# A change to a kernel

A Trainium2 kernel in raw Bass. Each change is traced through the code before it is run; then its result is given, and at the end why.

## The inputs

From the reference program:

~~~python
D_MODEL = 1024
BATCH = 1
SEQ = 256
DEPTH = 2
HEAD_DIM = 64
MIX_WIDTH = D_MODEL
MOBA_HEADS = 6
MLSTM_HEADS = 4
SWA_Q_HEADS = 6
SWA_KV_HEADS = 2
MOBA_WIDTH = MOBA_HEADS * HEAD_DIM
MLSTM_WIDTH = MLSTM_HEADS * HEAD_DIM
SWA_Q_WIDTH = SWA_Q_HEADS * HEAD_DIM
SWA_KV_WIDTH = SWA_KV_HEADS * HEAD_DIM
MOBA_BLOCK = 256
MOBA_TOPK = 3
MOBA_Q_CHUNK = 64
MLSTM_CHUNK = 64
CONV_WIDTH = 4
SWA_WINDOW = 128
ROPE_THETA = 10000.0
D_FF = 4 * D_MODEL
NORM_EPS = 1e-6
IN_SPLITS = (MOBA_WIDTH, MOBA_WIDTH, MOBA_WIDTH, SWA_Q_WIDTH, SWA_KV_WIDTH, SWA_KV_WIDTH, 2 * MLSTM_WIDTH, MLSTM_WIDTH, MLSTM_WIDTH, MLSTM_HEADS, MLSTM_HEADS)
IN_WIDTH = sum(IN_SPLITS)
GRID_W = 64
NA_HEADS = 8
NA_HEAD_DIM = 64
NA_WIN_ROWS = 8
NA_WIN_COLS = 16
NA_QCOL_BLOCK = NA_WIN_COLS
NA_KCOL_BLOCK = 2 * NA_WIN_COLS
SW_HEADS = 8
SW_KV_HEADS = 2
SW_HEAD_DIM = 64
SW_WINDOW = 128
SW_BLOCK = 128
REL_BUCKETS = 32
REL_MAX_DIST = 128
D_FF_2 = 2816
N_BRANCHES = 2
EPS = 1e-6
NEG = -1e30
def setup_inputs(seed=0):
    out = dict(first_inputs(seed))
    for name, value in second_inputs(seed + 1).items():
        if name != "x":
            out[name + "_2"] = value
    return out
def setup_inputs(seed=0):
    import zlib
    import numpy as np
    out = dict(_drawn_inputs(seed))
    spreads = {}
    factors = {'conv_b': 4.1,
     'igate_b': 8.0,
     'mlstm_norm': 4.509,
     'moba_q_norm': 8.0,
     'moba_k_norm': 8.0,
     'swa_q_norm': 8.0,
     'swa_k_norm': 8.0,
     'swa_sinks': 3.648,
     'ffn1_norm_2': 4.041,
     'mix_norm_2': 4.414,
     'b_gate_2': 8.0,
     'na_q_norm_2': 8.0,
     'na_k_norm_2': 8.0,
     'na_rpb_2': 8.0,
     'sw_q_norm_2': 8.0,
     'sw_k_norm_2': 8.0,
     'sw_sink_2': 8.0,
     't5_rel_table_2': 8.0,
     'ffn2_norm_2': 4.126}
    for name, (base, spread) in spreads.items():
        noise = np.random.default_rng([zlib.crc32(name.encode()), seed]).standard_normal(out[name].shape)
        drawn = base * np.exp(spread * noise) if base else spread * noise
        out[name] = __import__('jax').numpy.asarray(drawn.astype(out[name].dtype))
    for name, factor in factors.items():
        out[name] = (out[name] * factor).astype(out[name].dtype)
    return out
~~~

## The kernel

This version passes the check below. Parts that the changes do not touch are left out, as marked.

~~~python
from contextlib import ExitStack
import numpy as np
import concourse.bass as bass
from concourse import mybir
from concourse.alu_op_type import AluOpType as ALU
F32 = mybir.dt.float32
F32R = mybir.dt.float32r
ACT = mybir.ActivationFunctionType
X = mybir.AxisListType.X
P = 128
S = 256
T = S // P
D = 1024
DC = D // P
# ... lines 15 to 19 left out
FF1 = 4 * D
MOBA, LSTM, SWA, SWA_KV = 6, 4, 6, 2
# ... lines 22 to 33 left out
NA, SW, SW_KV = 8, 8, 2
NA_ROWS, NA_COLS = 8, 16
RPB_H, RPB_W = 2 * NA_ROWS - 1, 2 * NA_COLS - 1
WINDOW2 = 128
BUCKETS, MAX_DIST = 32, 128
FF2 = 2816
NAW, SWQW, SWKVW = NA * HD, SW * HD, SW_KV * HD
# ... lines 41 to 44 left out
ZVS = ZKS + SWKVW
ZG = ZVS + SWKVW
REL = 2 * S
# ... lines 48 to 51 left out
RAW, RING = 3, 4
PROBS = 4
TAIL = 3
AHEAD = 3
GROUP = 512
C_LN1, C_LN2, C_CONV, C_CONVB, C_IB, C_FB, C1 = 0, 8, 16, 32, 36, 37, 38
# ... lines 58 to 71 left out
OUT_ORDER = [0, 1, 2, 5, 6, 7, 3, 4]
def plan1():
    plan = []
# ... lines 75 to 81 left out
    plan = []
# ... lines 83 to 96 left out
PLAN1, PLAN2 = plan1(), plan2()
SLABS1, SLABS2 = len(PLAN1) // 2, len(PLAN2) // 2
USES1 = [len(range(s, SLABS1, RAW)) for s in range(RAW)]
USES2 = [len(range(s, SLABS2, RAW)) for s in range(RAW)]
class Book:
    def __init__(self):
        self.unit = 0
        self.made = 0
        self.fills = {}
        self.release = {}
        self.turns = 0
        self.marks = {}
    def fill(self, bank, released_by=None):
        n = self.fills[bank] = self.fills.get(bank, 0) + 1
        before = self.release.get(bank)
# ... lines 112 to 114 left out
        self.marks[name] = self.marks.get(name, 0) + n
        return self.marks[name]
def build(nc, a, out):
    ctx = ExitStack()
    with ctx:
# ... lines 120 to 126 left out
        def sem(name):
            return ctx.enter_context(nc.semaphore(name))
        x = sb("x_res", [P, T, D])
        work = sb("work", [P, 2048])
        a_hi = sb("a_hi", [P, DC, S], F32R)
        a_lo = sb("a_lo", [P, DC, S], F32R)
# ... lines 133 to 136 left out
        h_hi = sb("h_hi", [P, FF1 // P, S], F32R)
        h_lo = sb("h_lo", [P, FF1 // P, S], F32R)
# ... lines 139 to 142 left out
        ident = sb("ident", [P, P])
# ... lines 144 to 150 left out
        pcol = sb("pcol", [P, C1])
# ... lines 152 to 184 left out
        z2 = over("z2", [P, T, IN2])
# ... lines 186 to 215 left out
        acc = [ctx.enter_context(nc.psum_tensor(f"acc{i}", [P, GROUP], F32)) for i in range(4)]
        sc = [ctx.enter_context(nc.psum_tensor(f"sc{i}", [P, GROUP], F32)) for i in range(2)]
        tp = [ctx.enter_context(nc.psum_tensor(f"tp{i}", [P, GROUP], F32)) for i in range(2)]
        const_in = sem("const_in")
        x_in = sem("x_in")
        t5_dram = nc.dram_tensor("t5_by_distance", [SW, REL], F32).ap()
# ... lines 222 to 249 left out
        tp_full = [s["tp_full0"], s["tp_full1"]]
# ... lines 251 to 253 left out
        def wait(eng, what):
            if what is not None:
                eng.wait_ge(what[0], what[1])
# ... lines 257 to 259 left out
        def act_split(act, b, l, plan, slabs1, uses, to):
            while b.made < min(to, len(plan)):
                u = b.made
                name, chunks, c0, w = plan[u]
                n = len(chunks) * w
                j, slot = u // 2, (u // 2) % RAW
                if u % 2 == 0:
                    base = slabs1[slot]
                    act.wait_ge(slab_in[slot], (l * uses[slot] + base + j // RAW + 1) * 16)
                if u >= RING:
                    act.wait_ge(s["units_used"], u - RING + 1)
                nc.scalar.activation(w_hi[u % RING][:, 0:n], raw[slot][:, (u % 2) * HALF:(u % 2) * HALF + n],
                                     ACT.Copy).then_inc(s["unit_hi"], 1)
                b.made += 1
        def dve_split(dve, b, plan, to):
            while b.made < min(to, len(plan)):
                u = b.made
                name, chunks, c0, w = plan[u]
                n = len(chunks) * w
                slot = (u // 2) % RAW
                dve.wait_ge(s["unit_hi"], u + 1)
                nc.vector.tensor_tensor(w_lo[u % RING][:, 0:n], raw[slot][:, (u % 2) * HALF:(u % 2) * HALF + n],
                                        w_hi[u % RING][:, 0:n].bitcast(F32), ALU.subtract).then_inc(s["unit_lo"], 1)
                b.made += 1
                if u % 2:
                    dve.wait_ge(s["unit_lo"], u + 1)
                    dve.sem_inc(slab_free, 1)
        def products(b, plan, u, hi, lo, banks, first, last, shift, only=None):
            name, chunks, c0, w = plan[u]
            cols = min(w, GROUP)
            for i, c in enumerate(chunks):
                for t in range(T):
                    for n in range(w // cols):
# ... lines 293 to 300 left out
                        nc.tensor.matmul(o_, xh, wl, start=False, stop=False)
                        mm = nc.tensor.matmul(o_, xl, wh, start=False, stop=last and i == len(chunks) - 1)
# ... lines 303 to 309 stand in the diff
            to = [acc[i] for i in banks]
            tail = min(TAIL if len(banks) == 4 else 1, n_units)
            for n in range(n_units):
                if need is not None:
                    wait(pe, need(n))
                pe.wait_ge(s["unit_lo"], b.unit + n + 1)
                if n < n_units - tail:
                    products(b, plan, b.unit + n, hi, lo, to, n == 0, False, shift).then_inc(s["units_used"], 1)
            if tail == 1:
# ... lines 319 to 324 stand in the diff
                            mm.then_inc(s["units_used"], 1)
            b.unit += n_units
            for i in banks[:-1]:
                b.mark(f"acc_full{i}")
        def stream_done(b, banks, n_units):
            b.unit += n_units
            return [(acc_full[i], b.mark(f"acc_full{i}")) for i in banks[:-1]] + [(s["units_used"], b.unit)]
        def turn_fills(b):
            for f in range(DC // 2):
                b.turns += 1
                q = b.mark("tp") - 1
                bank = q % 2
# ... lines 337 to 371 stand in the diff
                ins = nc.scalar.activation(work[:, t * D:(t + 1) * D], x[:, t, :], ACT.Square,
# ... lines 373 to 375 left out
        def dve_norm(dve, b):
            n = b.mark("norm")
            dve.wait_ge(s["ssx_ready"], n)
            nc.vector.tensor_scalar(ms2[:, :], ss2[:, :], 1.0 / D, EPS, ALU.mult, ALU.add).then_inc(s["msx_ready"], 1)
# ... lines 380 to 382 left out
        def pool_norm(pool, b):
            n = b.mark("norm")
# ... lines 385 to 399 stand in the diff
        def layer_end(eng, name, b):
# ... lines 401 to 410 left out
        def _(sp):
# ... lines 412 to 440 left out
            with sp.Fori(0, DEPTH) as l:
                with sp.Fori(0, whole) as i:
                    for k in range(RAW):
                        src = a["slabs2"][bass.ds(l * SLABS2 + i * RAW + k, 1)].rearrange("o p n -> (o p) n")
                        sp.wait_ge(slab_free, l * SLABS2 + i * RAW + (done + k + 1 - RAW))
                        sp.dma_start(raw[k][:, :], src).then_inc(slab_in[k], 16)
                for k in range(SLABS2 - RAW * whole):
                    src = a["slabs2"][bass.ds(l * SLABS2 + (RAW * whole + k), 1)].rearrange("o p n -> (o p) n")
                    sp.wait_ge(slab_free, l * SLABS2 + (done + RAW * whole + k + 1 - RAW))
                    sp.dma_start(raw[k][:, :], src).then_inc(slab_in[k], 16)
                sp.wait_ge(slab_free, l * SLABS2 + (done + SLABS2))
                sp.sem_inc(streamed, 1)
# ... lines 453 to 467 stand in the diff
                for f in range(2):
                    bank, n, before = conv_fill(b)
                    wait(pe, before)
# ... lines 471 to 475 left out
                    mm.then_inc(tp_full[bank], 1)
# ... lines 477 to 506 left out
            def chunk_ready(n):
                if n == lstm_first:
                    pe.wait_ge(s["y_ready"], 1)
                    wait(pe, before)
                    for i in range(2):
                        for t in range(T):
                            mm = nc.tensor.transpose(tp[bank][:, i * S + t * P:i * S + (t + 1) * P],
# ... lines 514 to 529 stand in the diff
            pe_stream(pe, b, PLAN1, FF1 // P, h_hi, h_lo, range(4), released_x(b),
                      lambda n: (s["hid_lo"], n // 2 + 1) if n % 2 == 0 else None)
            b.mark("x_new", 4)
            pe.wait_ge(s["units_used"], b.unit)
# ... lines 534 to 579 left out
        HEADS1 = []
# ... lines 581 to 588 left out
        HEADS2 = []
# ... lines 590 to 653 left out
            def turn(i):
                bank, k, before = fills[i]["tp"]
                pe.wait_ge(s["prob_ready"], i + 1)
                wait(pe, before)
                blocks = 4 if full else 3
                src = prob[i % PROBS]
                for j in range(blocks):
                    frm = (j % 2) * 2 + j // 2 if full else j
                    mm = nc.tensor.transpose(tp[bank][:, j * P:(j + 1) * P], src[:, frm * P:(frm + 1) * P],
                                             ident[:, :])
                mm.then_inc(tp_full[bank], 1)
# ... lines 665 to 771 left out
        def act_heads(act, b, heads, split):
            fills = head_fills(b, heads)
            full = heads is HEADS2
            n = len(heads)
            tiles = [slice(0, S), slice(S, 2 * S)] if full else [slice(0, P), slice(P, 3 * P)]
            used = 2 * S if full else 3 * P
            probT = probT2 if full else probT1
            def exps(i):
                h, p = heads[i], i % PROBS
                if h["kind"] == "lstm":
                    act.wait_ge(s["d_seen"], h["h"] + 1)
                    for t in range(T):
                        m = gcol[:, t, 0, h["h"]:h["h"] + 1]
                        ins = nc.scalar.activation(prob[p][:, tiles[t]], prob[p][:, tiles[t]], ACT.Exp, bias=m,
                                                   scale=-1.0)
                    ins.then_inc(s["exp_done"], 1)
                    return
                soft = sum(g["kind"] != "lstm" for g in heads[:i + 1])
                act.wait_ge(s["score_seen"], soft)
                if h["sink"] is not None:
                    sk = sinks(heads)[:, h["sink"]:h["sink"] + 1]
                    nc.scalar.activation(esink[:, p, :], nmx[:, p, :], ACT.Exp, bias=sk)
                for t in range(T):
                    ins = nc.scalar.activation(prob[p][:, tiles[t]], prob[p][:, tiles[t]], ACT.Exp, scale=-1.0,
                                               bias=nmx[:, p, t:t + 1], accum_out=esum[:, p, t:t + 1])
                ins.then_inc(s["exp_done"], 1)
            def copy(i):
                bank, k, _ = fills[i]["tp"]
                act.wait_ge(tp_full[bank], k)
                nc.scalar.copy(probT[:, (i % 2) * GROUP:(i % 2) * GROUP + used], tp[bank][:, 0:used]).then_inc(s["probT_ready"], 1)
            def pair(i):
                h = heads[i]
                if h["kind"] == "lstm" or h["half"] == 0:
                    return
                bank, k, _ = fills[i]["o"]
                act.wait_ge(acc_full[bank], k)
                nc.scalar.activation(a_hi[:, h["chunk"], :], acc[bank][:, 0:S], ACT.Copy).then_inc(s["pair_hi"], 1)
            for i in range(n + 5):
                if n <= i < n + RING:
                    split(b.unit + i - n + 1)
                if i < n:
                    exps(i)
                if 3 <= i < n + 3:
                    copy(i - 3)
                if i >= 5:
                    pair(i - 5)
# ... lines 818 to 834 left out
        def act_layer1(act, l):
            b = Book()
# ... lines 837 to 846 stand in the diff
                if g == CONV_AFTER + 1:
                    for f in range(2):
                        bank, k, _ = conv_fill(b)
                        act.wait_ge(tp_full[bank], k)
# ... lines 851 to 857 stand in the diff
                for t in range(T):
                    wait(act, full[t])
                    nc.scalar.activation(z1[:, t, c0:c0 + w], acc[2 * (g % 2) + t][:, 0:w], ACT.Identity,
                                         scale=rstd[:, t:t + 1]).then_inc(s["z_act"], 1)
# ... lines 862 to 870 left out
            for f in range(5):
                bank, k, _ = heads_fill(b)
                act.wait_ge(tp_full[bank], k)
                copy_heads(hT1, kz1, f, 3, tp[bank], 2).then_inc(s["heads_t"], 1)
# ... lines 875 to 879 left out
            ins.then_inc(s["silu_conv"], 1)
# ... lines 881 to 902 stand in the diff
                if g >= 2:
                    act.wait_ge(s["act_ready"], g - 1)
                for t in range(T):
                    wait(act, full[t])
                    ins = nc.scalar.activation(act_out[g % 2][:, t, :], acc[2 * (g % 2) + t][:, 0:w], ACT.Relu,
                                               scale=rstd[:, t:t + 1])
                ins.then_inc(s["relu_out"], 1)
# ... lines 910 to 929 stand in the diff
                    gain = prow[:, 0:4 * HD].rearrange("p (y d) -> p y d", d=HD)
                    for t in range(T):
                        nc.vector.tensor_tensor(rope_gc[:, t], rope_c[:, t], gain, ALU.mult)
# ... lines 933 to 939 left out
                if g == QK_GROUP + 1:
                    dve.wait_ge(s["z_act"], 2 * (QK_GROUP + 1))
                    dve.wait_ge(s["tables_ready"], 1)
                    for h0, nh, y in TYPES1:
                        for t in range(T):
                            ins = nc.vector.tensor_tensor(by_head(qk[:, :, :])[:, t, h0:h0 + nh, :],
# ... lines 946 to 952 stand in the diff
                    tick(dve, b, dve_chain, nc.vector.tensor_reduce(ssq[:, 0:m].rearrange("p (t h) -> p t h", t=T),
                                                                    by_head(sq1[:, :, :]), X, ALU.add))
# ... lines 955 to 959 left out
            dve.wait_ge(tp_full[bank], k)
# ... lines 961 to 996 left out
            nc.vector.scalar_tensor_tensor(out=g_row[:, 1, :], in0=g_cum[:, :], scalar=-1.0, in1=g_m[:, :],
                                           op0=ALU.mult, op1=ALU.subtract).then_inc(s["gate_rows"], 1)
            for f in range(5):
                heads_fill(b)
            bank, k, _ = gcol_fill(b)
# ... lines 1002 to 1008 stand in the diff
                                                                   in1=den[:, :, :], op0=ALU.mult, op1=ALU.max))
            tick(dve, b, dve_chain, nc.vector.tensor_tensor(dabs[:, :, :], dabs[:, :, :], floor[:, :, :], ALU.max))
            tick(dve, b, dve_chain, nc.vector.reciprocal(drec[:, :, :], dabs[:, :, :]))
            dve.wait_ge(s["units_used"], b.unit)
            dve.wait_ge(acc_full[2], b.marks["acc_full2"])
            m = T * LSTM
            nc.vector.tensor_tensor(lstm_h[:, :, :].rearrange("p t (h d) -> p (t h) d", d=HD),
                                    acc[2][:, :].rearrange("p (m d) -> p m d", d=HD),
                                    drec[:, :, :].rearrange("p t h -> p (t h)").unsqueeze(2).broadcast_to([P, m, HD]),
                                    ALU.mult).then_inc(s["lstm_seen"], 1)
# ... lines 1019 to 1022 left out
            tick(dve, b, dve_chain, nc.vector.tensor_tensor(lstm_q[:, :, :], lstm_h[:, :, :], lstm_h[:, :, :], ALU.mult))
            tick(dve, b, dve_chain, nc.vector.tensor_reduce(ssq[:, 0:m].rearrange("p (t h) -> p t h", t=T),
# ... lines 1025 to 1051 stand in the diff
                nc.vector.tensor_tensor(r, r, r, ALU.mult).then_inc(s["act_ready"], 1)
                b.mark("act_ready")
# ... lines 1054 to 1061 stand in the diff
            b = Book()
            pool_norm(pool, b)
# ... lines 1064 to 1083 left out
        def pool_end(pool):
            pool.wait_ge(layer_done, 3)
            pool.sem_clear(range(min(nums), max(nums) + 1))
# ... lines 1087 to 1112 stand in the diff
                act_split(act, b, l, PLAN2, base, USES2, b.unit + n + AHEAD)
                full = stream_done(b, (0, 1), n)
# ... lines 1115 to 1119 left out
                for t in range(T):
                    wait(act, full[t])
                    ins = nc.scalar.activation(silu_out[:, t, 0:w], acc[t][:, 0:w], ACT.Silu, scale=rstd[:, t:t + 1])
                ins.then_inc(s["silu_done"], 1)
                if g:
                    act_hidden(act, b, g - 1, FG2[g - 1][1])
# ... lines 1126 to 1139 stand in the diff
                dve_split(dve, b, PLAN2, b.unit + n + AHEAD)
                stream_done(b, (0, 1), n)
                if g:
                    dve_hidden(dve, b, g - 1, FG2[g - 1][1])
                dve_split(dve, b, PLAN2, b.unit + n + AHEAD)
                full = stream_done(b, (2, 3), n)
                dve.wait_ge(s["silu_done"], b.mark("silu"))
                if g == 0:
                    dve.wait_ge(s["rstd_ready"], rn)
                for t in range(T):
                    wait(dve, full[t])
                    ins = nc.vector.scalar_tensor_tensor(out=act_out[g % 2][:, t, 0:w], in0=acc[2 + t][:, 0:w],
                                                         scalar=rstd[:, t:t + 1], in1=silu_out[:, t, 0:w],
# ... lines 1153 to 1160 stand in the diff
        def z2_released(g):
            if g < PLAIN2:
# ... lines 1163 to 1180 stand in the diff
                for f in range(7):
                    bank, n, before = heads_fill(b)
                    wait(pe, before)
                    for i, c in enumerate(TILES2[2 * f:2 * f + 2]):
                        for t in range(T):
                            mm = nc.tensor.transpose(tp[bank][:, i * S + t * P:i * S + (t + 1) * P],
# ... lines 1187 to 1202 stand in the diff
            b = Book()
# ... lines 1204 to 1216 stand in the diff
                n = len(by_columns("", D, c0, w))
                if g == HEADS_AFTER + 1:
                    for f in range(7):
                        bank, k, _ = heads_fill(b)
                        m = len(TILES2[2 * f:2 * f + 2])
                        act.wait_ge(tp_full[bank], k)
                        copy_heads(hT2, kz2, f, 4, tp[bank], m).then_inc(s["heads_t"], 1)
# ... lines 1224 to 1227 left out
                if g < PLAIN2:
                    wait(act, full[0])
                    nc.scalar.activation(z2[:, 0, c0:c0 + w], acc[2 * (g % 2)][:, 0:w], ACT.Identity,
                                         scale=rstd[:, 0:1]).then_inc(s["z_act"], 1)
                if g == PLAIN2 - 1:
                    act.wait_ge(s["z_act"], PLAIN2)
                    act.wait_ge(s["z_dve"], PLAIN2)
                    for h0, c1, m in RUNS2:
                        ins = nc.scalar.activation(sq2[:, :, h0 * HD:(h0 + m) * HD], z2[:, :, c1:c1 + m * HD],
# ... lines 1237 to 1251 stand in the diff
            layer_end(act, "act", b)
        def dve_layer2(dve, l):
            b = Book()
# ... lines 1255 to 1263 stand in the diff
            for g, (c0, w) in enumerate(IN2_GROUPS):
                n = len(by_columns("", D, c0, w))
                dve_split(dve, b, PLAN2, b.unit + n + AHEAD)
                full = stream_done(b, (2 * (g % 2), 2 * (g % 2) + 1), n)
# ... lines 1268 to 1293 left out
                if g == PLAIN2 + 1:
                    dve.wait_ge(s["rsh_ready"], 1)
                    for h0, c1, m in RUNS2:
                        zz = by_head(z2[:, :, c1:c1 + m * HD])
# ... lines 1298 to 1303 stand in the diff
                            ins = nc.vector.tensor_tensor(zz, zz, gain2[:, y:y + 1, :].broadcast_to([P, m, HD]),
                                                          ALU.mult)
                    ins.then_inc(s["normed"], 1)
            for f in range(7):
# ... lines 1308 to 1318 stand in the diff
                        c = ZG + (i // 2) * D + n * GROUP
                        to = work[:, t * D + n * GROUP:t * D + (n + 1) * GROUP] if i == 0 else act_out[0][:, t, :]
                        ins = nc.vector.tensor_tensor(to, acc[i + t][:, :], z2[:, t, c:c + GROUP], ALU.mult)
                    ins.then_inc(s[done], 1)
                dve.wait_ge(s["sw_out"], n + 1)
# ... lines 1324 to 1333 stand in the diff
            b = Book()
# ... lines 1335 to 1395 left out
    scale = np.array([-HD ** -0.5, 1, -HD ** -0.5, 1], f)
# ... lines 1397 to 1464 left out
~~~

## The check

Each version is built for the chip and then run in the instruction-level simulator with its race detector on. The run must end, and the outputs must be finite and agree with the reference within bounds. A version can fail by a data race, a semaphore race, a deadlock, NaN or inf, wrong values, a read of memory that it has not written, or a refusal by the build. The simulator fills memory that was never written with NaN and refuses most reads of bytes that still belong to an earlier tile.

## Change 1, to the kernel above

~~~diff
--- before.py
+++ after.py
@@ -303,7 +303,7 @@
                         if last and i == len(chunks) - 1 and bank != len(banks) - 1:
                             mm.then_inc(acc_full[acc.index(banks[bank])], 1)
             return mm
-        def pe_stream(pe, b, plan, n_units, hi, lo, banks, released_by, need=None, shift=0):
+        def pe_stream(pe, b, plan, n_units, hi, lo, banks, released_by, need=None, shift=0, late=None):
             for k, i in enumerate(banks):
                 _, before = b.fill(("acc", i), released_by[k])
                 wait(pe, before)
@@ -319,6 +319,8 @@
                 products(b, plan, b.unit + n, hi, lo, to, n == 0, True, shift).then_inc(s["units_used"], 1)
             else:
                 for bank in range(len(banks)):
+                    if bank == len(banks) - 1 and late is not None:
+                        late()
                     for n in range(n_units - tail, n_units):
                         mm = products(b, plan, b.unit + n, hi, lo, to, n == 0, n == n_units - 1, shift, bank)
                         if bank == len(banks) - 1:
@@ -337,35 +339,73 @@
                 n, before = b.fill(("tp", bank), (s["turn_lo"], b.turns))
                 yield f, bank, n, before, b.turns
         def pe_turn(pe, b, src, need):
-            for f, bank, n, before, k in turn_fills(b):
-                wait(pe, need(f))
-                wait(pe, before)
-                for i in range(2):
-                    for t in range(T):
+            fills = list(turn_fills(b))
+            def do(n):
+                for f, bank, _, before, k in fills[:n]:
+                    wait(pe, need(f))
+                    wait(pe, before)
+                    for i in range(2):
+                        for t in range(T):
+                            c = 2 * f + i
+                            mm = nc.tensor.transpose(tp[bank][:, i * S + t * P:i * S + (t + 1) * P],
+                                                     src(t, c), ident[:, :])
+                    mm.then_inc(tp_full[bank], 1)
+                del fills[:n]
+            return do
+        def turned(b, turn, per=2, last=None):
+            last = b.turns if last is None else last
+            def need(n):
+                c = n * per
+                if c in (2, 4):
+                    turn(1)
+                return (s["turn_lo"], last - 3 + c // 2)
+            return need
+        def act_turn(act, b, gain):
+            fills = list(turn_fills(b))
+            def do(n):
+                for f, bank, k, _, _ in fills[:n]:
+                    act.wait_ge(tp_full[bank], k)
+                    for i in range(2):
                         c = 2 * f + i
-                        mm = nc.tensor.transpose(tp[bank][:, i * S + t * P:i * S + (t + 1) * P],
-                                                 src(t, c), ident[:, :])
-                mm.then_inc(tp_full[bank], 1)
-        def turned(b):
-            return lambda n: (s["turn_lo"], b.turns - 3 + n)
-        def act_turn(act, b, gain):
-            for f, bank, n, before, k in turn_fills(b):
-                act.wait_ge(tp_full[bank], n)
-                for i in range(2):
-                    c = 2 * f + i
-                    g = 1.0 if gain is None else pcol[:, gain + c:gain + c + 1]
-                    ins = nc.scalar.activation(a_hi[:, c, :], tp[bank][:, i * S:(i + 1) * S], ACT.Identity, scale=g)
-                ins.then_inc(s["turn_hi"], 1)
+                        g = 1.0 if gain is None else pcol[:, gain + c:gain + c + 1]
+                        ins = nc.scalar.activation(a_hi[:, c, :], tp[bank][:, i * S:(i + 1) * S], ACT.Identity,
+                                                   scale=g)
+                    ins.then_inc(s["turn_hi"], 1)
+                del fills[:n]
+            return do
         def dve_turn(dve, b, gain):
-            for f, bank, n, before, k in turn_fills(b):
-                dve.wait_ge(s["turn_hi"], k)
-                for i in range(2):
-                    c = 2 * f + i
-                    g = 1.0 if gain is None else pcol[:, gain + c:gain + c + 1]
-                    ins = nc.vector.scalar_tensor_tensor(out=a_lo[:, c, :], in0=tp[bank][:, i * S:(i + 1) * S],
-                                                         scalar=g, in1=a_hi[:, c, :].bitcast(F32),
-                                                         op0=ALU.mult, op1=ALU.subtract)
-                ins.then_inc(s["turn_lo"], 1)
+            fills = list(turn_fills(b))
+            def do(n):
+                for f, bank, _, _, k in fills[:n]:
+                    dve.wait_ge(s["turn_hi"], k)
+                    for i in range(2):
+                        c = 2 * f + i
+                        g = 1.0 if gain is None else pcol[:, gain + c:gain + c + 1]
+                        ins = nc.vector.scalar_tensor_tensor(out=a_lo[:, c, :], in0=tp[bank][:, i * S:(i + 1) * S],
+                                                             scalar=g, in1=a_hi[:, c, :].bitcast(F32),
+                                                             op0=ALU.mult, op1=ALU.subtract)
+                    ins.then_inc(s["turn_lo"], 1)
+                del fills[:n]
+            return do
+        def act_next(b, split, turn):
+            split(b.unit + 1)
+            turn(2)
+            split(b.unit + 2)
+            turn(1)
+            split(b.unit + 3)
+            turn(1)
+        def dve_next(b, split, add, turn):
+            split(b.unit + 1)
+            if add is not None:
+                add(3)
+            turn(1)
+            if add is not None:
+                add(1)
+            turn(1)
+            split(b.unit + 2)
+            turn(1)
+            split(b.unit + 3)
+            turn(1)
         def act_norm(act, b, need):
             wait(act, need)
             for t in range(T):
@@ -385,15 +425,17 @@
             pool.wait_ge(s["msx_ready"], n)
             nc.gpsimd.tensor_tensor(rstd[:, :], ms2[:, :], half[:, 0:T], ALU.pow).then_inc(s["rstd_ready"], 1)
         def dve_add_x(dve, b, scale, n_units):
-            full = stream_done(b, range(4), n_units)
-            for n in range(2):
-                for t in range(T):
-                    i = n * T + t
-                    wait(dve, full[i])
+            banks = list(enumerate(stream_done(b, range(4), n_units)))
+            def do(k):
+                for i, full in banks[:k]:
+                    wait(dve, full)
+                    n, t = i // T, i % T
                     xs = x[:, t, n * GROUP:(n + 1) * GROUP]
                     nc.vector.scalar_tensor_tensor(out=xs, in0=acc[i][:, :], scalar=scale, in1=xs, op0=ALU.mult,
                                                    op1=ALU.add).then_inc(s["x_new"], 1)
                     b.mark("x_new")
+                del banks[:k]
+            return do
         def released_x(b):
             m = b.marks.get("x_new", 0)
             return [(s["x_new"], m + 1 + i) for i in range(4)]
@@ -453,15 +495,21 @@
             sp.wait_ge(x_final, 1)
             sp.dma_start(out.rearrange("o (t p) d -> p (o t) d", p=P), x[:, :, :]).then_inc(stored, 16)
             sp.wait_ge(stored, 16)
+        def x_need(b, to_come=0):
+            k = b.marks.get("x_new", 0) + to_come
+            return lambda f: (s["x_new"], k - 2 + 2 * (f // 2))
+        def x_chunk(t, c):
+            return x[:, t, c * P:(c + 1) * P]
         QK_GROUP = (QK1 * HD - 1) // GROUP
         CONV_AFTER = (ZXF + LSTM - 1) // GROUP + 1
         def pe_layer1(pe):
             b = Book()
-            pe_turn(pe, b, lambda t, c: x[:, t, c * P:(c + 1) * P], lambda f: None)
+            turn = pe_turn(pe, b, x_chunk, lambda f: None)
+            turn(2)
             for g, (c0, w) in enumerate(groups(IN1)):
                 pe_stream(pe, b, PLAN1, len(by_columns("", D, c0, w)), a_hi, a_lo,
                           [2 * (g % 2), 2 * (g % 2) + 1], [(s["z_act"], 2 * g + 1), (s["z_act"], 2 * g + 2)],
-                          turned(b) if g == 0 else None)
+                          turned(b, turn) if g == 0 else None)
                 if g != CONV_AFTER:
                     continue
                 pe.wait_ge(s["z_act"], 2 * CONV_AFTER)
@@ -514,16 +562,16 @@
                                                      lstm_h[:, t, i * P:(i + 1) * P], ident[:, :])
                     mm.then_inc(tp_full[bank], 1)
                 return (s["pair_lo"], min(n, lstm_first) + 1)
-            pe_stream(pe, b, PLAN1, DC, a_hi, a_lo, range(4), released_x(b), chunk_ready)
+            b_x = released_x(b)
+            turn = pe_turn(pe, b, x_chunk, x_need(b, 4))
+            pe_stream(pe, b, PLAN1, DC, a_hi, a_lo, range(4), b_x, chunk_ready, late=lambda: turn(1))
+            turn(1)
             b.mark("x_new", 4)
-            xn = b.marks["x_new"]
-            pe_turn(pe, b, lambda t, c: x[:, t, c * P:(c + 1) * P],
-                    lambda f: (s["x_new"], xn - 2 + 2 * (f // 2)))
             gs = groups(FF1)
             for g, (c0, w) in enumerate(gs):
                 pe_stream(pe, b, PLAN1, len(by_columns("", D, c0, w)), a_hi, a_lo,
                           [2 * (g % 2), 2 * (g % 2) + 1], [(s["relu_out"], g + 1)] * 2,
-                          turned(b) if g == 0 else None)
+                          turned(b, turn) if g == 0 else None)
                 if g:
                     pe_hidden(pe, b, g - 1, gs[g - 1][1])
             pe_hidden(pe, b, len(gs) - 1, gs[-1][1])
@@ -837,10 +885,10 @@
             act.dma_start(prow[:, 0:R1], a["prow1"][bass.ds(l, 1)].rearrange("o p n -> (o p) n")
                           .broadcast_to([P, R1])).then_inc(s["rows_in"], 16)
             zero = [0] * RAW
-            act_split(act, b, l, PLAN1, zero, USES1, 2)
+            def split(to):
+                act_split(act, b, l, PLAN1, zero, USES1, to)
             act.wait_ge(s["cols_ready"], 1)
-            act_turn(act, b, C_LN1)
-            act_split(act, b, l, PLAN1, zero, USES1, AHEAD)
+            act_next(b, split, act_turn(act, b, C_LN1))
             act_norm(act, b, None)
             for g, (c0, w) in enumerate(groups(IN1)):
                 n = len(by_columns("", D, c0, w))
@@ -851,7 +899,7 @@
                         nc.scalar.copy(xT[:, 2 * f:2 * f + 2, :], tp[bank][:, :].rearrange("p (c s) -> p c s", s=S))\
                             .then_inc(s["conv_seen"], 1)
                     gate_fill(b)
-                act_split(act, b, l, PLAN1, zero, USES1, b.unit + n + AHEAD)
+                split(b.unit + n + AHEAD)
                 full = stream_done(b, (2 * (g % 2), 2 * (g % 2) + 1), n)
                 if g == 0:
                     act.wait_ge(s["rstd_ready"], 1)
@@ -881,22 +929,21 @@
             gcol_fill(b)
             act.wait_ge(s["gcol_ready"], 1)
             nc.scalar.activation(floor[:, :, :], gcol[:, :, 1, :], ACT.Exp).then_inc(s["floor_ready"], 1)
-            act_heads(act, b, HEADS1, lambda to: act_split(act, b, l, PLAN1, zero, USES1, to))
-            act_split(act, b, l, PLAN1, zero, USES1, b.unit + OUT_ORDER.index(3) + AHEAD)
+            act_heads(act, b, HEADS1, split)
+            split(b.unit + OUT_ORDER.index(3) + AHEAD)
             bank, n, _, k = y_fill(b)
             act.wait_ge(tp_full[bank], n)
             nc.scalar.activation(a_hi[:, 3:5, :], tp[bank][:, :].rearrange("p (c s) -> p c s", s=S), ACT.Copy)\
                 .then_inc(s["pair_hi"], 1)
-            act_split(act, b, l, PLAN1, zero, USES1, b.unit + DC + AHEAD)
+            split(b.unit + DC)
             stream_done(b, range(4), DC)
             b.mark("x_new", 4)
-            act_turn(act, b, C_LN2)
+            act_next(b, split, act_turn(act, b, C_LN2))
             act_norm(act, b, (s["x_new"], b.marks["x_new"]))
-            act_split(act, b, l, PLAN1, zero, USES1, b.unit + RING)
             gs = groups(FF1)
             for g, (c0, w) in enumerate(gs):
                 n = len(by_columns("", D, c0, w))
-                act_split(act, b, l, PLAN1, zero, USES1, b.unit + n + AHEAD)
+                split(b.unit + n + AHEAD)
                 full = stream_done(b, (2 * (g % 2), 2 * (g % 2) + 1), n)
                 if g == 0:
                     act.wait_ge(s["rstd_ready"], 2)
@@ -910,20 +957,20 @@
                 if g:
                     act_hidden(act, b, g - 1, gs[g - 1][1])
             act_hidden(act, b, len(gs) - 1, gs[-1][1])
-            act_split(act, b, l, PLAN1, zero, USES1, len(PLAN1))
+            split(len(PLAN1))
             layer_end(act, "act", b)
         def dve_layer1(dve, l):
             b = Book()
             nc.vector.tensor_copy(pcol[:, 0:C1], pcol1[:, bass.ds(l, 1), :].rearrange("p o n -> p (o n)"))\
                 .then_inc(s["cols_ready"], 1)
             dve.wait_ge(s["cols_ready"], 1)
-            dve_split(dve, b, PLAN1, 2)
-            dve_turn(dve, b, C_LN1)
-            dve_split(dve, b, PLAN1, AHEAD)
+            def split(to):
+                dve_split(dve, b, PLAN1, to)
+            dve_next(b, split, None, dve_turn(dve, b, C_LN1))
             dve_norm(dve, b)
             for g, (c0, w) in enumerate(groups(IN1)):
                 n = len(by_columns("", D, c0, w))
-                dve_split(dve, b, PLAN1, b.unit + min(2, n) + AHEAD)
+                split(b.unit + min(2, n) + AHEAD)
                 if g == 1:
                     dve.wait_ge(const_in, 16 * n_const)
                     dve.wait_ge(s["rows_in"], 16)
@@ -946,7 +993,7 @@
                                                           by_head(z1[:, :, 0:QK1 * HD])[:, t, h0:h0 + nh, :],
                                                           rope_gc[:, t, y:y + 1, :].broadcast_to([P, nh, HD]), ALU.mult)
                     ins.then_inc(s["rope_a_ready"], 1)
-                dve_split(dve, b, PLAN1, b.unit + n + AHEAD)
+                split(b.unit + n + AHEAD)
                 if g == QK_GROUP + 1:
                     m = T * QK1
                     dve.wait_ge(s["sq_ready"], 1)
@@ -1002,7 +1049,7 @@
             dve.wait_ge(tp_full[bank], k)
             nc.vector.tensor_copy(gcol[:, :, :, :].rearrange("p t i h -> p (t i h)"), tp[bank][:, 0:4 * LSTM])\
                 .then_inc(s["gcol_ready"], 1)
-            dve_heads(dve, b, HEADS1, lambda to: dve_split(dve, b, PLAN1, to))
+            dve_heads(dve, b, HEADS1, split)
             dve.wait_ge(s["prob_ready"], len(HEADS1))
             dve.wait_ge(s["floor_ready"], 1)
             tick(dve, b, dve_chain, nc.vector.scalar_tensor_tensor(out=dabs[:, :, :], in0=den[:, :, :], scalar=-1.0,
@@ -1025,27 +1072,25 @@
                                                             by_head(lstm_q[:, :, :]), X, ALU.add))
             nc.vector.tensor_scalar(msq[:, 0:m], ssq[:, 0:m], 1.0 / HD, EPS, ALU.mult, ALU.add)\
                 .then_inc(s["ms_ready"], 1)
-            dve_split(dve, b, PLAN1, b.unit + RING + 2)
+            split(b.unit + RING + 2)
             dve.wait_ge(s["rsh_ready"], 2)
             hh = lstm_h[:, :, :].rearrange("p t (h d) -> p (t h) d", d=HD)
             tick(dve, b, dve_chain, nc.vector.tensor_tensor(hh, hh, rstd_h[:, 0:m].unsqueeze(2)
                                                             .broadcast_to([P, m, HD]), ALU.mult))
             g = prow[:, R_MN:R_MN + LSTM * HD].unsqueeze(1).broadcast_to([P, T, LSTM * HD])
             nc.vector.tensor_tensor(lstm_h[:, :, :], lstm_h[:, :, :], g, ALU.mult).then_inc(s["y_ready"], 1)
-            dve_split(dve, b, PLAN1, b.unit + OUT_ORDER.index(3) + AHEAD)
+            split(b.unit + OUT_ORDER.index(3) + AHEAD)
             bank, n, _, k = y_fill(b)
             dve.wait_ge(s["pair_hi"], k)
             nc.vector.tensor_tensor(a_lo[:, 3:5, :], tp[bank][:, :].rearrange("p (c s) -> p c s", s=S),
                                     a_hi[:, 3:5, :].bitcast(F32), ALU.subtract).then_inc(s["pair_lo"], 1)
-            dve_split(dve, b, PLAN1, b.unit + DC + AHEAD)
-            dve_add_x(dve, b, 1.0, DC)
-            dve_turn(dve, b, C_LN2)
+            split(b.unit + DC)
+            dve_next(b, split, dve_add_x(dve, b, 1.0, DC), dve_turn(dve, b, C_LN2))
             dve_norm(dve, b)
-            dve_split(dve, b, PLAN1, b.unit + RING)
             gs = groups(FF1)
             for g, (c0, w) in enumerate(gs):
                 n = len(by_columns("", D, c0, w))
-                dve_split(dve, b, PLAN1, b.unit + n + AHEAD)
+                split(b.unit + n + AHEAD)
                 stream_done(b, (2 * (g % 2), 2 * (g % 2) + 1), n)
                 dve.wait_ge(s["relu_out"], g + 1)
                 r = act_out[g % 2][:, :, :]
@@ -1054,8 +1099,8 @@
                 if g:
                     dve_hidden(dve, b, g - 1, gs[g - 1][1])
             dve_hidden(dve, b, len(gs) - 1, gs[-1][1])
-            dve_split(dve, b, PLAN1, len(PLAN1))
-            dve_add_x(dve, b, 1.0, FF1 // P)
+            split(len(PLAN1))
+            dve_add_x(dve, b, 1.0, FF1 // P)(4)
             dve.wait_ge(s["x_new"], b.marks["x_new"])
             layer_end(dve, "dve", b)
         def pool_layer1(pool):
@@ -1087,26 +1132,31 @@
             for e in go.values():
                 pool.sem_inc(e, 1)
         FG2 = groups(FF2)
-        def pe_ffn2(pe, b, need):
-            pe_turn(pe, b, lambda t, c: x[:, t, c * P:(c + 1) * P], need)
+        def pe_ffn2(pe, b, turn, turn_next):
             hid0 = b.marks.get("hid", 0)
             for g, (c0, w) in enumerate(FG2):
                 n = len(by_columns("", D, c0, w))
                 k = b.mark("silu")
                 pe_stream(pe, b, PLAN2, n, a_hi, a_lo, [0, 1], [(s["silu_done"], k)] * 2,
-                          turned(b) if g == 0 else None)
+                          turned(b, turn) if g == 0 else None)
                 if g:
                     pe_hidden(pe, b, g - 1, FG2[g - 1][1])
                 pe_stream(pe, b, PLAN2, n, a_hi, a_lo, [2, 3], [(s["act_ready"], k)] * 2)
             pe_hidden(pe, b, len(FG2) - 1, FG2[-1][1])
-            pe_stream(pe, b, PLAN2, FF2 // P, h_hi, h_lo, range(4), released_x(b),
-                      lambda n: (s["hid_lo"], hid0 + n // 2 + 1) if n % 2 == 0 else None)
+            b_x = released_x(b)
+            if turn_next:
+                turn = pe_turn(pe, b, x_chunk, x_need(b, 4))
+            pe_stream(pe, b, PLAN2, FF2 // P, h_hi, h_lo, range(4), b_x,
+                      lambda n: (s["hid_lo"], hid0 + n // 2 + 1) if n % 2 == 0 else None,
+                      late=(lambda: turn(2)) if turn_next else None)
             b.mark("x_new", 4)
+            return turn
         def act_ffn2(act, b, l, base, need):
             gain = b.mark("ffn") - 1
-            act_turn(act, b, 2 * DC * gain)
+            def split(to):
+                act_split(act, b, l, PLAN2, base, USES2, to)
+            act_next(b, split, act_turn(act, b, 2 * DC * gain))
             act_norm(act, b, need)
-            act_split(act, b, l, PLAN2, base, USES2, b.unit + RING)
             rn = b.marks["norm"]
             for g, (c0, w) in enumerate(FG2):
                 n = len(by_columns("", D, c0, w))
@@ -1126,14 +1176,15 @@
                 act_split(act, b, l, PLAN2, base, USES2, b.unit + n + AHEAD)
                 stream_done(b, (2, 3), n)
             act_hidden(act, b, len(FG2) - 1, FG2[-1][1])
-            act_split(act, b, l, PLAN2, base, USES2, b.unit + FF2 // P + AHEAD)
+            act_split(act, b, l, PLAN2, base, USES2, b.unit + FF2 // P)
             stream_done(b, range(4), FF2 // P)
             b.mark("x_new", 4)
-        def dve_ffn2(dve, b):
+        def dve_ffn2(dve, b, add):
             gain = b.mark("ffn") - 1
-            dve_turn(dve, b, 2 * DC * gain)
+            def split(to):
+                dve_split(dve, b, PLAN2, to)
+            dve_next(b, split, add, dve_turn(dve, b, 2 * DC * gain))
             dve_norm(dve, b)
-            dve_split(dve, b, PLAN2, b.unit + RING)
             rn = b.marks["norm"]
             for g, (c0, w) in enumerate(FG2):
                 n = len(by_columns("", D, c0, w))
@@ -1153,8 +1204,8 @@
                                                          op0=ALU.mult, op1=ALU.mult)
                 ins.then_inc(s["act_ready"], 1)
             dve_hidden(dve, b, len(FG2) - 1, FG2[-1][1])
-            dve_split(dve, b, PLAN2, b.unit + FF2 // P + AHEAD)
-            dve_add_x(dve, b, 0.5, FF2 // P)
+            dve_split(dve, b, PLAN2, b.unit + FF2 // P)
+            return dve_add_x(dve, b, 0.5, FF2 // P)
         NG2 = len(IN2_GROUPS)
         PLAIN2 = len(groups(ZG))
         Z_DVE2 = PLAIN2 + 2 * (NG2 - PLAIN2)
@@ -1163,18 +1214,16 @@
                 return [(s["z_act"], g + 1), (s["z_dve"], g + 1)]
             k = PLAIN2 + 2 * (g - PLAIN2)
             return [(s["z_dve"], k + 1), (s["z_dve"], k + 2)]
-        def x_need(b):
-            k = b.marks["x_new"]
-            return lambda f: (s["x_new"], k - 2 + 2 * (f // 2))
         TILES2 = [c + i * P for c in (ZQA, ZQS, ZKA) for i in range(4)] + [ZKS]
         HEADS_AFTER = PLAIN2 + 2
         def pe_layer2(pe):
             b = Book()
-            pe_ffn2(pe, b, lambda f: None)
-            pe_turn(pe, b, lambda t, c: x[:, t, c * P:(c + 1) * P], x_need(b))
+            turn = pe_turn(pe, b, x_chunk, lambda f: None)
+            turn(2)
+            turn = pe_ffn2(pe, b, turn, True)
             for g, (c0, w) in enumerate(IN2_GROUPS):
                 pe_stream(pe, b, PLAN2, len(by_columns("", D, c0, w)), a_hi, a_lo, [2 * (g % 2), 2 * (g % 2) + 1],
-                          z2_released(g), turned(b) if g == 0 else None)
+                          z2_released(g), turned(b, turn) if g == 0 else None)
                 if g != HEADS_AFTER:
                     continue
                 pe.wait_ge(s["normed"], 1)
@@ -1187,16 +1236,20 @@
                                                      z2[:, t, c:c + P], ident[:, :])
                     mm.then_inc(tp_full[bank], 1)
             pe_heads(pe, b, HEADS2)
+            turn = pe_turn(pe, b, lambda t, c: work[:, t * D + c * P:t * D + (c + 1) * P],
+                           lambda f: (s["merged"], f // 2 + 1))
             for n in range(2):
                 pe_stream(pe, b, PLAN2, 2, a_hi, a_lo, [0, 1], [(s["na_out"], n + 1)] * 2,
                           lambda i: (s["pair_lo"], 8) if n == 0 and i == 0 else None)
+                if n == 1:
+                    turn(2)
                 pe_stream(pe, b, PLAN2, 2, a_hi, a_lo, [2, 3], [(s["sw_out"], n + 1)] * 2, None, NAW // P)
-            pe_turn(pe, b, lambda t, c: work[:, t * D + c * P:t * D + (c + 1) * P],
-                    lambda f: (s["merged"], f // 2 + 1))
-            pe_stream(pe, b, PLAN2, DC, a_hi, a_lo, range(4), released_x(b),
-                      lambda n: (s["turn_lo"], b.turns - 3 + n // 2))
+            b_x = released_x(b)
+            next_turn = pe_turn(pe, b, x_chunk, x_need(b, 4))
+            pe_stream(pe, b, PLAN2, DC, a_hi, a_lo, range(4), b_x, turned(b, turn, 1, b.turns - 4),
+                      late=lambda: next_turn(2))
             b.mark("x_new", 4)
-            pe_ffn2(pe, b, x_need(b))
+            pe_ffn2(pe, b, next_turn, False)
             pe.wait_ge(s["units_used"], b.unit)
             layer_end(pe, "pe", b)
         def act_layer2(act, l):
@@ -1204,13 +1257,14 @@
             base = [DEPTH * u for u in USES1]
             act.dma_start(prow[:, 0:R2], a["prow2"][bass.ds(l, 1)].rearrange("o p n -> (o p) n")
                           .broadcast_to([P, R2])).then_inc(s["rows_in"], 16)
-            act_split(act, b, l, PLAN2, base, USES2, 2)
+            def split(to):
+                act_split(act, b, l, PLAN2, base, USES2, to)
             act.wait_ge(s["cols_ready"], 1)
             act_ffn2(act, b, l, base, None)
             act.wait_ge(s["x_new"], b.marks["x_new"])
             act.dma_start(na_bias[:, :, :, :], na_skew[bass.ds(l, 1)].rearrange("o p t h k -> (o p) t h k"))\
                 .then_inc(s["bias_in"], 16)
-            act_turn(act, b, DC)
+            act_next(b, split, act_turn(act, b, DC))
             act_norm(act, b, (s["x_new"], b.marks["x_new"]))
             rn = b.marks["norm"]
             for g, (c0, w) in enumerate(IN2_GROUPS):
@@ -1237,15 +1291,16 @@
                                                    ACT.Square)
                     ins.then_inc(s["sq_ready"], 1)
             act.wait_ge(s["z_dve"], Z_DVE2)
-            zg = z2[:, :, ZG:ZG + 2 * D]
-            nc.scalar.activation(zg, zg, ACT.Sigmoid).then_inc(s["g_ready"], 1)
-            act_heads(act, b, HEADS2, lambda to: act_split(act, b, l, PLAN2, base, USES2, to))
-            act_split(act, b, l, PLAN2, base, USES2, b.unit + 8 + AHEAD)
+            act_heads(act, b, HEADS2, split)
+            zg = z2[:, :, ZG:ZG + 2 * D].rearrange("p t (i n c) -> p t i n c", i=2, n=2)
+            for n in range(2):
+                nc.scalar.activation(zg[:, :, :, n, :], zg[:, :, :, n, :], ACT.Sigmoid).then_inc(s["g_ready"], 1)
+            split(b.unit + 8 + 1)
             for n in range(2):
                 stream_done(b, (0, 1), 2)
                 stream_done(b, (2, 3), 2)
-            act_turn(act, b, None)
-            act_split(act, b, l, PLAN2, base, USES2, b.unit + DC + AHEAD)
+            act_next(b, split, act_turn(act, b, None))
+            split(b.unit + DC)
             stream_done(b, range(4), DC)
             b.mark("x_new", 4)
             act_ffn2(act, b, l, base, (s["x_new"], b.marks["x_new"]))
@@ -1255,9 +1310,10 @@
             nc.vector.tensor_copy(pcol[:, 0:C2], pcol2[:, bass.ds(l, 1), :].rearrange("p o n -> p (o n)"))\
                 .then_inc(s["cols_ready"], 1)
             dve.wait_ge(s["cols_ready"], 1)
-            dve_split(dve, b, PLAN2, 2)
-            dve_ffn2(dve, b)
-            dve_turn(dve, b, DC)
+            def split(to):
+                dve_split(dve, b, PLAN2, to)
+            add = dve_ffn2(dve, b, None)
+            dve_next(b, split, add, dve_turn(dve, b, DC))
             dve_norm(dve, b)
             rn = b.marks["norm"]
             nh = 2 * NA + SW + SW_KV
@@ -1298,6 +1354,7 @@
                         r = rstd_h[:, 0:T * nh].rearrange("p (t h) -> p t h", t=T)[:, :, h0:h0 + m]
                         ins = nc.vector.tensor_tensor(zz, zz, r.unsqueeze(3).broadcast_to([P, T, m, HD]), ALU.mult)
                     tick(dve, b, dve_chain, ins)
+                if g == PLAIN2 + 2:
                     for y, (c1, m) in enumerate(TYPES2):
                         for t in range(T):
                             zz = by_head(z2[:, :, c1:c1 + m * HD])[:, t]
@@ -1308,11 +1365,15 @@
                 heads_fill(b)
             dve.wait_ge(t5_in, 16)
             dve.wait_ge(s["bias_ready"], 1)
-            dve_heads(dve, b, HEADS2, lambda to: dve_split(dve, b, PLAN2, to))
-            dve.wait_ge(s["g_ready"], 1)
+            dve_heads(dve, b, HEADS2, split)
+            turn = dve_turn(dve, b, None)
             for n in range(2):
                 for i, done in ((0, "na_out"), (2, "sw_out")):
-                    dve_split(dve, b, PLAN2, b.unit + 2 + AHEAD)
+                    split(b.unit + 2 + (AHEAD if n == 0 else 1))
+                    if i == 0:
+                        dve.wait_ge(s["g_ready"], n + 1)
+                    elif n == 1:
+                        turn(2)
                     full = stream_done(b, (i, i + 1), 2)
                     for t in range(T):
                         wait(dve, full[t])
@@ -1324,10 +1385,12 @@
                 both = work[:, :].rearrange("p (t d) -> p t d", t=T)[:, :, n * GROUP:(n + 1) * GROUP]
                 nc.vector.tensor_tensor(both, both, act_out[0][:, :, :], ALU.add).then_inc(s["merged"], 1)
                 dve.wait_ge(s["merged"], n + 1)
-            dve_turn(dve, b, None)
-            dve_split(dve, b, PLAN2, b.unit + DC + AHEAD)
-            dve_add_x(dve, b, 1.0, DC)
-            dve_ffn2(dve, b)
+            split(b.unit + 2)
+            turn(1)
+            split(b.unit + 3)
+            turn(1)
+            split(b.unit + DC)
+            dve_ffn2(dve, b, dve_add_x(dve, b, 1.0, DC))(4)
             dve.wait_ge(s["x_new"], b.marks["x_new"])
             layer_end(dve, "dve", b)
         def pool_layer2(pool):
~~~

### Trace

**1. The hunks in order.**
- `pe_stream`: new `late`, called before the last bank's tail.
- `pe_turn`, `act_turn`, `dve_turn`: now return `do(n)`, with the `tp` fills booked at creation. They touch `tp`, `a_hi`, `a_lo`, `tp_full`, `turn_hi`, `turn_lo`.
- `turned`: issues turns 2 and 3 inside the stream.
- `act_next`, `dve_next`: mix unit splits, x adds and turns.
- `dve_add_x`: returns `do(k)`.
- - `x_need`: moved up, with `to_come`; `x_chunk` is new.
- - Layer 1 on PE, ACT and DVE: the input and output streams use these; the last split before the output stream's end now asks for `b.unit + DC`.
- `pe_ffn2`, `act_ffn2`, `dve_ffn2`: same treatment, splits stop at `b.unit + FF2 // P`.
- Layer 2 mixer: the gain product moves to `g == PLAIN2 + 2`, the sigmoid goes after the heads in two halves (`g_ready` 1, 2), and the turn of `work` is interleaved.

**2. Booking order.** Do eager fills change bank counts? `turn_fills` changes only `b.turns`, the `tp` mark and the `tp` fills. Between creation and use, the printed streams fill only `acc` banks. In layer 2's output stream, PE creates `next_turn` first, so `b.turns` is already 4 higher, and `turned(b, turn, 1, b.turns - 4)` takes that off. In layer 1, `chunk_ready` uses a `before` from a fill whose lines are left out. The printed lines show no miscount.

**3. Layer 1, first stream.** PE runs `turn(2)`. ACT makes unit 1 and turns 0 and 1. DVE makes `unit_lo` 1 and the same two turns. At `need(1)`, c = 2, PE issues fill 2, having needed only unit 0. ACT makes unit 2 and takes fill 2. At `need(2)`, c = 4, PE issues fill 3, having used units 0 and 1, so `unit_lo` 2 was enough. ACT and DVE have both made 2 by then. This closes.

**4. Layer 1, output stream.** Is `a_hi` overwritten while the tail still reads it? The tail holds units 5, 6, 7. With `OUT_ORDER = [0, 1, 2, 5, 6, 7, 3, 4]` these should be chunks 7, 3, 4. `late` issues only fill 0, whose ACT copy writes chunks 0 and 1. Fill 1 (chunks 2, 3) is transposed by the `turn(1)` after the stream. The Trainium skill's TensorE page says matmuls complete in program order, so `tp_full` for fill 1 implies that the reads of chunk 3 are over. No overlap.

Can the ring block it? Call the stream's first unit U. `late` runs with `units_used` at U + 5 and needs two x adds. DVE's `split(b.unit + 1)` asks up to unit index U + 8, which its `split(b.unit + OUT_ORDER.index(3) + AHEAD)`, to U + 9, has already made. ACT makes it when `units_used` reaches U + 8 - 4 + 1 = U + 5, which holds. In layer 1 ACT makes that unit in `split(b.unit + OUT_ORDER.index(3) + AHEAD)`, to U + 9, ahead of `split(b.unit + DC)` and `act_next`. No `x_new` wait comes before it; `act_norm` comes afterwards. DVE then adds three banks (`acc_full0` to `acc_full2` precede `late`), PE passes, and bank 3 finishes. This closes.

**5. Layer 2, first FFN down stream.** Let V be its first unit; `FF2 // P` = 22. Can every engine pass from this stream to the next turn?

ACT ends `act_ffn2` with `act_split(act, b, l, PLAN2, base, USES2, b.unit + FF2 // P)`, so `unit_hi` stands at V + 22. The previous split aimed only at V + `AHEAD` = V + 3, so no extra unit exists. Then `b.mark("x_new", 4)`, and back in `act_layer2`:

`act.wait_ge(s["x_new"], b.marks["x_new"])`

That is an unchanged line asking for `x_new` ≥ 4. It stands before the bias DMA and before `act_next(b, split, act_turn(act, b, DC))`, where unit V + 22 would be made.

DVE ends with `dve_split(dve, b, PLAN2, b.unit + FF2 // P)`, count V + 22, and returns the add unexecuted. `dve_next` starts with `split(b.unit + 1)`, where `b.unit` is V + 22 because `stream_done` ran eagerly. `dve_split` issues `dve.wait_ge(s["unit_hi"], u + 1)` with u = V + 22, so it waits for `unit_hi` ≥ V + 23. Only afterwards comes `add(3)`, which increments `x_new`.

So ACT waits for `x_new` 4, which only DVE's adds give, and DVE waits for `unit_hi` V + 23, which only ACT's next split gives. Does anything else increment either one? The printed `x_new` increment is in `dve_add_x` and that of `unit_hi` in `act_split`. PE cannot help: it stops in `late`, `turn(2)`, at `x_new` ≥ 4 - 2 = 2. The removed code split to `b.unit + FF2 // P + AHEAD` on both engines, which gave DVE its units before this wait. The cycle does not depend on timing.

**6. Layer 2, merge streams.** Let W be the first of the eight merge units. PE's early `turn(2)` at n = 1 lets ACT write `a_hi` chunks 0 to 3. The stream that follows has shift `NAW // P` = 4 and reads chunks 4 to 7, and the stream before it has completed in order. DVE's `split` for the last stream reaches W + 9, needing `units_used` W + 5, which the third stream gives. Both close.

**7. Layer 2, output stream from `work`.** Here per = 1, so fill 2 is issued at `need(2)` and fill 3 at `need(4)`. Before `need(4)`, PE must pass n = 3, that is `unit_lo` ≥ W + 8 + 4 = W + 12. ACT has W + 9 from `split(b.unit + 8 + 1)`; its `act_next` makes W + 10, then fill 2, then `split(b.unit + 3)` = W + 11, then waits in `turn(1)` for fill 3. DVE likewise stops at W + 11. Unit W + 12 is made only by the later `split(b.unit + DC)`. PE waits for that unit and ACT waits for fill 3: a second certain cycle, later in the program.

**8. Remaining places.** The gain product at `g == PLAIN2 + 2` increments `normed` in the group where PE, at `HEADS_AFTER`, waits for it. The half sigmoids give `g_ready` 1 and 2, and DVE waits for n + 1 before reading gate half n. Whether another buffer overlays the gate columns during the heads stands in left-out lines and is not needed for the verdict.

**9. Weighing.** The layer 1 hand-overs close. In layer 2, the unchanged ACT wait for all of `x_new` now precedes the unit that DVE needs before its first add. That cycle is met on every schedule in the first pass of layer 2, ahead of the one in step 7. No data or semaphore race was found before it. The forecast is a deadlock.

Verdict before the run: it deadlocks (chance of passing: 3 in 100).

### Result

The version deadlocked.

~~~text
DeadlockException: Deadlock detected!
simulate(): machine quiescent with 21 timeline(s) still parked — deadlock:
  core 0 I-3120: parked on SemWait { wait: SyncWait { sync_type: semaphore, id: 141, ant_name: Some("x_new"), wait_mode: sem_ge_imm, wait_value: Some(2), wait_reg: None }, receive_overhead_ns: 12 }
  core 0 I-7700: parked on SemWait { wait: SyncWait { sync_type: semaphore, id: 123, ant_name: Some("unit_hi"), wait_mode: sem_ge_imm, wait_value: Some(67), wait_reg: None }, receive_overhead_ns: 7 }
  core 0 I-8479: parked on SemWait { wait: SyncWait { sync_type: semaphore, id: 137, ant_name: Some("msx_ready"), wait_mode: sem_ge_imm, wait_value: Some(2), wait_reg: None }, receive_overhead_ns: 35 }
[cut]
~~~

## Trying a fix

Step 5 found this. `x_new` 2 is PE's `late` wait; `unit_hi` 67 is DVE's V + 23, likely with V = 44. `msx_ready` 2 is Pool waiting downstream. The cut message omits ACT's wait. Step 7's second cycle, from `c in (2, 4)` with `per` 1, is mended too.

~~~diff
--- before.py
+++ after.py
@@ -357,5 +357,5 @@
             def need(n):
                 c = n * per
-                if c in (2, 4):
+                if c in (2, 2 + per):
                     turn(1)
                 return (s["turn_lo"], last - 3 + c // 2)
@@ -1262,8 +1262,8 @@
             act.wait_ge(s["cols_ready"], 1)
             act_ffn2(act, b, l, base, None)
+            act_next(b, split, act_turn(act, b, DC))
             act.wait_ge(s["x_new"], b.marks["x_new"])
             act.dma_start(na_bias[:, :, :, :], na_skew[bass.ds(l, 1)].rearrange("o p t h k -> (o p) t h k"))\
                 .then_inc(s["bias_in"], 16)
-            act_next(b, split, act_turn(act, b, DC))
             act_norm(act, b, (s["x_new"], b.marks["x_new"]))
             rn = b.marks["norm"]
~~~

ACT now makes unit V + 22, which needs `units_used` V + 19, reached before `late`; DVE then adds and the hand-over closes. The bias DMA keeps its full `x_new` wait. With `per` 1, fill 3 goes out at n = 3, before `unit_lo` W + 12 is asked for; with `per` 2 nothing changes. The remaining risk is an overlay in left-out lines, above all on the gate columns during the heads, since the sigmoid now follows them. Passing is more likely than not. Chance of passing: 75 in 100.

The patched version passed the check.

The patched version was run in the simulator, not on a chip. The patch cures both cycles by reordering ACT's work and issuing fill 3 one unit earlier when `per` is 1. The bias DMA gives up being issued before the interleaved turns. Neither edit was run alone, so no printed message reports the second cycle; it rests on the count in step 7. V = 44 is the message's 67 less 23, not a count from the plan's lines, which are left out; the overlay of the gate columns stays unread.

## Why change 1 failed

The deciding rule comes from the code: a wait can be met only if its increment does not itself come after that wait. The removed look-ahead, `b.unit + FF2 // P + AHEAD`, had made DVE's units before ACT's wait for all of `x_new`. The second cycle breaks the same rule: fill 3 has to be issued before PE asks for a unit that ACT makes after it. A chip would hang too; the Trainium skill's page on debugging hangs names unsatisfiable semaphore waits as a cause (not run).

The trace in hindsight. The forecast was right, and step 5 decided it. Step 7's second cycle also holds by recount: ACT stops at W + 11 while PE needs W + 12. The first run ended before reaching it, and the patched version removes it, since `c in (2, 2 + per)` gives n = 2 and 3 with `per` 1. Step 4's chunk order for the tail relied on `OUT_ORDER` with the plan's lines left out. Step 8 left the overlay of the gate columns open; the patched version brought no objection there from the simulator, but the lines themselves were not read.

To carry over. When a look-ahead of weight units is trimmed to the exact end of a stream and the next units move into an interleaved helper, check each older wait that stands before that helper: its increment may now need a unit the helper makes. For a helper reused with another step, recount at which loop index each turn is issued.
